# A change to a kernel

A Trainium2 kernel in raw Bass. Each change is traced through the code before it is run; then its result is given, and at the end why.

## The inputs

From the reference program:

~~~python
D_MODEL = 2048
BATCH = 1
SEQ = 256
DEPTH = 1
DEC_BATCH = 8
DEC_SEQ = 1
PAST_LEN = 2048
PAGE_SIZE = 128
S5_WIDTH = D_MODEL // 2
S5_GROUP = 16
S5_GROUPS = S5_WIDTH // S5_GROUP
S5_STATE = 64
HG_WIDTH = D_MODEL // 2
HG_HEAD_DIM = 128
HG_HEADS = HG_WIDTH // HG_HEAD_DIM
HG_CHUNK = 64
SPLIT_SIZES = (S5_WIDTH, HG_WIDTH, HG_WIDTH, HG_WIDTH, HG_WIDTH, D_MODEL, D_MODEL)
IN_COLS = sum(SPLIT_SIZES)
SPLIT_POINTS = tuple(np.cumsum(SPLIT_SIZES)[:-1].tolist())
N_GROUPS = 4
EXPERTS_PER_GROUP = 8
N_EXPERTS = N_GROUPS * EXPERTS_PER_GROUP
TOP_K = 2
D_EXPERT = 256
PLE_DIM = 256
DEEPNORM_ALPHA = (2 * DEPTH) ** 0.25
DEEPNORM_BETA = (8 * DEPTH) ** -0.25
LN_EPS = 1e-5
RMS_EPS = 1e-6
DT_MIN = 1e-3
DT_MAX = 1e-1
kernel_name = "s5_hgrn2_gated_parallel_hiermoe_decoder_step"
F32 = jnp.float32
~~~

The reference program's inputs, by name, type and shape:

~~~text
x_prompt: float32 [1, 256, 2048]
x_sample: float32 [8, 1, 2048]
p_prompt: float32 [1, 1, 256, 256]
p_sample: float32 [1, 8, 1, 256]
state_s5_re: float32 [1, 8, 64, 64]
state_s5_im: float32 [1, 8, 64, 64]
state_hgrn: float32 [1, 8, 8, 128, 128]
w_in: float32 [1, 2048, 9216]
s5_lambda_re: float32 [1, 64, 64]
s5_lambda_im: float32 [1, 64, 64]
s5_log_dt: float32 [1, 64]
s5_b_re: float32 [1, 64, 64, 16]
s5_b_im: float32 [1, 64, 64, 16]
s5_c_re: float32 [1, 64, 16, 64]
s5_c_im: float32 [1, 64, 16, 64]
s5_d: float32 [1, 1024]
s5_w_glu: float32 [1, 1024, 1024]
hg_lower_bounds: float32 [1, 1024]
hg_norm_gain: float32 [1, 128]
w_branch_a: float32 [1, 1024, 2048]
w_branch_b: float32 [1, 1024, 2048]
w_out: float32 [1, 2048, 2048]
ln1_gain: float32 [1, 2048]
ln1_bias: float32 [1, 2048]
w_group_router: float32 [1, 2048, 4]
b_group_router: float32 [1, 4]
w_expert_router: float32 [1, 2048, 32]
b_expert_router: float32 [1, 32]
w_exp_gate: float32 [1, 32, 2048, 256]
w_exp_up: float32 [1, 32, 2048, 256]
w_exp_down: float32 [1, 32, 256, 2048]
w_ple_proj: float32 [1, 256, 2048]
w_ple_gate: float32 [1, 2048, 2048]
ln2_gain: float32 [1, 2048]
ln2_bias: float32 [1, 2048]
~~~

## The kernel

This version passes the check below. Parts that the changes do not touch are left out, as marked.

~~~python
from contextlib import ExitStack
import numpy as np
import concourse.bass as bass
from concourse import mybir
F32 = mybir.dt.float32
F32R = mybir.dt.float32r
I32 = mybir.dt.int32
U32 = mybir.dt.uint32
ALU = mybir.AluOpType
ACT = mybir.ActivationFunctionType
AX_X = mybir.AxisListType.X
P = 128
D = 2048
KD = D // P
T = 256
NB = 8
NT = T + NB
HALF = 128
W = 1024
KW = W // P
NST = 32
HEADS = 8
HG = 4
GROUPS, EPG, FE = 4, 8, 256
NEXP = GROUPS * EPG
RM = 10
FILLERS = (40, 12)
FIXED = 8
# ... lines 29 to 67 left out
N_IN, N_GLU, N_BB, N_BA, N_O, N_END = 0, 72, 76, 84, 92, 108
SPLIT_IN = 8
def is_split(n):
    return n < 4 * SPLIT_IN or n >= N_GLU
def split_count(n):
    return n if n <= 4 * SPLIT_IN else (4 * SPLIT_IN if n <= N_GLU else n - N_GLU + 4 * SPLIT_IN)
def build(nc, t, outs):
    base = (nc.sbuf_base + 63) // 64 * 64
    end = nc.sbuf_usable_end
    R_CONST = base
    R_XT = R_CONST + 17920
    R_Z = R_XT + KD * NT * 4
    ZSZ = KW * NT * 4
    R_GAB = R_Z + 5 * ZSZ
    R_RAW = R_GAB + 2 * KD * NT * 4
    R_HI = R_RAW + RD * 8192
    R_AR = R_HI + RH * 8192
    assert R_AR + 59520 <= end
    used_const = [R_CONST]
    def at(name, off, shape, dt=F32):
        return nc.alloc_sbuf_tensor_at(name, shape, dt, offset=off)
    def const(name, shape, dt=F32):
        size = 4
        for s in shape[1:]:
            size *= s
        off = used_const[0]
        used_const[0] = off + (size + 31) // 32 * 32
        assert used_const[0] <= R_XT, name
# ... lines 96 to 101 left out
    maskJ, maskC, maskB = small[:, 0:4], small[:, 4:6], small[:, 6:8]
# ... lines 103 to 107 left out
    dskip = const("dskip", [P, KW])
    gnorm = const("gnorm", [P, 1])
    lbraw = const("lbraw", [P, KW])
    lb = const("lb", [P, KW])
    oml = const("oml", [P, KW])
# ... lines 113 to 115 left out
    fin = const("fin", [P, 2, NST])
    finT_at = used_const[0]
    finT = const("finT", [NST, 2, 128])
    ab = const("ab", [P, 2, NST])
    mag = const("mag", [P, NST])
# ... lines 121 to 124 left out
    XT = at("XT", R_XT, [P, KD, NT])
    U = at("U", R_Z, [P, KW, NT])
    Q = at("Q", R_Z + ZSZ, [P, KW, NT])
    FG = at("FG", R_Z + 2 * ZSZ, [P, KW, NT])
    IV = at("IV", R_Z + 3 * ZSZ, [P, KW, NT])
    G = at("G", R_Z + 4 * ZSZ, [P, KW, NT])
    GA = at("GA", R_GAB, [P, KD, NT])
    GB = at("GB", R_GAB + KD * NT * 4, [P, KD, NT])
    XH = at("XH", R_GAB, [P, KD, NT], F32R)
    XL = at("XL", R_GAB + KD * NT * 4, [P, KD, NT], F32R)
# ... lines 135 to 137 left out
    xtok = at("xtok", R_AR, [P, 3, D])
    Pr = at("Pr", R_AR, [P, NST, HALF])
    Pi = at("Pi", R_AR + 16384, [P, NST, HALF])
    BBT = at("BBT", R_AR + 32768, [P, 2, KW, 128])
    CT = at("CT", R_AR + 40960, [P, 2, KW, 128])
    wA = at("wA", R_AR + 49152, [P, 2, T])
    wB = at("wB", R_AR + 51200, [P, 2, T])
    ws = at("ws", R_AR + 53248, [P, 2, T])
    xst = at("xst", R_AR + 55296, [P, 2, 2, T])
    o = R_Z + 3 * ZSZ
    braw = at("braw", o, [P, 2, NST, 16])
    craw = at("craw", o + 4096, [P, 2, KW, 64])
    o = R_Z + 4 * ZSZ
    yblk = at("yblk", o, [P, 2, NST, 32])
# ... lines 152 to 157 stand in the diff
    o = R_AR + 49152
    parnat = at("parnat", o, [NST, 3, 128])
    snat = at("snat", o + 1536, [P, 2, 2, 128])
    dtn = at("dtn", o + 3584, [NST, 2])
    sT = at("sT", o + 3616, [P, 2, 256])
    ublk = at("ublk", o + 5664, [P, KW, 4, NB])
    st1 = at("st1", o + 6688, [P, 256])
    st2 = at("st2", o + 7712, [P, 256])
    assert o + 8736 <= R_AR + 59392
    PP = at("PP", R_AR, [P, HG, T])
    SS = at("SS", R_AR + 4096, [P, HG, T])
    kt = at("kt", R_AR + 8192, [P, 2, HG, T])
    qt = at("qt", R_AR + 16384, [P, 2, HG, T])
# ... lines 171 to 174 left out
    S0 = at("S0", R_AR + 41088, [P, HG, 128])
    stS = at("stS", R_AR + 43136, [P, 2, NB, 128])
    sktok = at("sktok", R_AR + 51328, [NB, HG * 128])
# ... lines 178 to 188 stand in the diff
    YBL = at("YBL", R_AR + 5 * ZSZ, [P, KW, NT], F32R)
    MH = at("MH", R_Z + ZSZ, [P, KD, NT], F32R)
    ML = at("ML", R_Z + 3 * ZSZ, [P, KD, NT], F32R)
    htok = at("htok", R_AR, [P, 3, D])
    wrr = at("wrr", R_AR + 40960, [P, KD, 36])
# ... lines 194 to 196 left out
    HT = at("HT", R_XT, [P, KD, NT])
    plebuf = at("plebuf", sigtmp_at, [P, 4, NT])
    atok = at("atok", R_Z, [P, 3, D])
    hH = at("hH", R_AR + 24576, [P, 2, KD, 128], F32R)
    hL = at("hL", R_AR, [P, 2, KD, 128], F32R)
    hS = at("hS", R_AR + 52384, [P, KD, 128], F32R)
    assert R_AR + 52384 + 8192 <= end
# ... lines 204 to 208 left out
    Xg = at("Xg", R_Z + 24576, [P, KD, 256])
# ... lines 210 to 215 left out
    ln2 = at("ln2", R_Z + 24576, [P, 2, D])
    ln2row = at("ln2row", finT_at, [16, 256])
    ynorm = at("ynorm", R_GAB, [P, 3, D])
    logT = at("logT", R_Z + 40960, [36, NT])
    wrb = at("wrb", R_AR + 43264, [P, KD, 36])
    lnrow = at("lnrow", R_AR + 45568, [KD, 2, 128])
# ... lines 222 to 259 left out
    ln1 = const("ln1", [P, 2, KD])
    lnk = const("lnk", [P, 2, KD])
# ... lines 262 to 267 left out
    flag = const("flag", [P, 1], I32)
    order = const("order", [P, NEXP], I32)
    with ExitStack() as ctx:
        def sem(name):
# ... lines 272 to 278 stand in the diff
        m_land = [sem(f"expert_chunk_landed{n}") for n in range(RM)]
        hi_done, lo_done, chunk_used = sem("high_done"), sem("low_done"), sem("chunk_used")
        acc_ready = sem("tile_summed")
        acc_read = [sem(f"bank{m}_read") for m in range(4)]
# ... lines 283 to 287 left out
        a_hi, a_lo, a_raw = sem("act_high"), sem("act_low"), sem("act_raw")
# ... lines 289 to 296 left out
        yt_ready, gelu_done = sem("y_ready"), sem("gelu_done")
        outT, st_out = sem("states_transposed"), sem("stores_done")
# ... lines 299 to 303 left out
        h_fin, h_done = sem("hg_final"), sem("hg_done")
# ... lines 305 to 325 left out
        def chunk(n):
# ... lines 327 to 329 left out
            if n < N_GLU:
                return view(t["w_in"], n % 4, n // 4, 4, 512)
            if n < N_BB:
                return view(t["s5_w_glu"], (n - N_GLU) % 2, (n - N_GLU) // 2, 4, 512)
            if n < N_BA:
                return view(t["w_branch_b"], (n - N_BB) % 2, (n - N_BB) // 2, 4, 512)
            if n < N_O:
                return view(t["w_branch_a"], (n - N_BA) % 2, (n - N_BA) // 2, 4, 512)
            return view(t["w_out"], (n - N_O) % 4, (n - N_O) // 4, 4, 512)
        def ahead_of(n):
# ... lines 340 to 346 stand in the diff
        steps = [0, 1, 1.75, 2.5, 3.25, 4, 4.75, 5.25, 5.75, 6.25, 6.75, 7.5, 8.25, 9, 9.75, 10.5]
        hg_quarter = {}
        for hg in range(2):
            for p, at_ in enumerate(steps):
# ... lines 351 to 400 left out
        def by_feature(x):
            return x.rearrange("p (k f) -> p f k", k=KD)
# ... lines 403 to 405 left out
        def summed(eng, blk, m):
# ... lines 407 to 409 left out
            for b0, n0, kqs in ((BLK_O, N_O, 4), (BLK_BA, N_BA, 2), (BLK_BB, N_BB, 2),
                                (BLK_GLU, N_GLU, 2), (BLK_IN, N_IN, 4)):
                if blk >= b0:
                    eng.wait_ge(chunk_used, n0 + kqs * (blk - b0 + 1))
# ... lines 414 to 416 left out
        def _(pe):
# ... lines 418 to 430 left out
            def mm3(out, wh, wl, xh, xl, start, stop):
                mm(out, wh, xh, start, False)
                mm(out, wh, xl, False, False)
# ... lines 434 to 441 stand in the diff
                                               ident[0:tn, 0:tn])
                last.then_inc(misc_ready, 1)
            def dense_chunk(n, blk, nk, kq, last_kq, xh, xl, xraw, slot, hslot, ahead=None):
                for m in range(4):
# ... lines 446 to 449 left out
                    for k in range(nk):
                        cols = slice(k * 512 + m * 128, k * 512 + (m + 1) * 128)
                        first, stop = kq == 0 and k == 0, last_kq and k == nk - 1
                        kx = kq * nk + k
                        if xh is None:
                            ins = mm(bank[m][:, 0:NT], raw[:, slot, cols], xraw[:, kx], first, stop)
                        else:
                            ins = mm3(bank[m][:, 0:NT], hi[:, hslot, cols], lo[:, slot, cols],
                                      xh[:, kx], xl[:, kx], first, stop)
                    if last_kq and m < 3:
                        ins.then_inc(acc_ready, 1)
                ins.then_inc(chunk_used, 1)
            def s5_b(tau):
                k, j = divmod(tau, 4)
                rows = slice(32 * j, 32 * j + 32)
                if tau >= 2:
                    pe.wait_ge(bu_read, tau - 1)
                for ri in range(2):
                    last = mm(bank[4 + tau % 2][:, ri * T:(ri + 1) * T], BBT[rows, ri, k, :],
                              U[rows, k, 0:T], True, True)
                last.then_inc(bu_ready, 1)
            ybank = {}
            def s5_c(tau):
                k, j = divmod(tau, 4)
# ... lines 474 to 476 left out
                pe.wait_ge(xt_ready, tau + 1)
# ... lines 478 to 486 left out
            def hgrn(hg, p):
# ... lines 488 to 502 left out
                if p <= 7:
                    if p:
                        pe.wait_ge(h_q, 7 * hg + p)
                    else:
                        pe.wait_ge(bu_read, NST)
                    for hp in range(2):
# ... lines 509 to 511 left out
                        for q in range(4):
                            hh, c = 2 * hp + q // 2, q % 2
                            cs = slice(c * 128, (c + 1) * 128)
# ... lines 515 to 570 left out
            for c in range(N_GLU):
# ... lines 572 to 619 left out
                if c == S5_END:
                    s5_c(NST - 2)
                    s5_c(NST - 1)
                    pe.wait_ge(yt_ready, KW)
# ... lines 624 to 645 left out
            def dense(n0, n1, blk0, kqs, xh, xl, after=None, parts=(0, 0)):
                for n in range(n0, n1):
                    kq, blk = (n - n0) % kqs, blk0 + (n - n0) // kqs
                    if n - n0 < parts[1]:
                        pe.wait_ge(a_lo, parts[0] + kq)
# ... lines 651 to 658 left out
            pe.wait_ge(a_lo, 3)
# ... lines 660 to 685 left out
            def to_tokens(name, src, ready):
                def go(j):
                    pe.wait_ge(ready, j + 1)
# ... lines 689 to 707 left out
            def fixed_counts():
                b = side("fixed")
                pe.wait_ge(oh_ready, 2)
                for tt, (t0, tn) in enumerate(TOK):
                    cs = slice(tt * FIXED, (tt + 1) * FIXED)
# ... lines 713 to 718 left out
            def counts():
                b = side("rank")
                pe.wait_ge(oh_ready, 3)
                for tt, (t0, tn) in enumerate(TOK):
                    cs = slice(tt * NEXP, (tt + 1) * NEXP)
# ... lines 724 to 738 left out
            def ple_gate(cb, kq):
                c = m_at["pg", cb, kq]
                m_landed(pe, c)
                if cb == 0 and kq == 0:
                    pe.wait_ge(ht_done, KD)
# ... lines 744 to 962 left out
        def _(sp):
            cc = t["consts"]
            def small_inputs():
# ... lines 966 to 979 left out
                sp.dma_start(small[:, :], cc[:, C_MJ:C_MJ + 24]).then_inc(s_const, 16)
                sp.dma_start(rowsel[:, :, :], cc[0:HG, C_RS:C_RS + 512].rearrange("p (h n) -> p h n", h=HG)).then_inc(
                    s_const, 16)
# ... lines 983 to 990 stand in the diff
                    s_x[i], 16)
            sp.dma_start(dtn[:, :], t["s5_log_dt"][0].rearrange("(t g) -> t g", g=2)).then_inc(s_par, 16)
            for i, n in enumerate(("s5_lambda_re", "s5_lambda_im")):
                sp.dma_start(parnat[:, i, :], t[n][0].rearrange("(t g) n -> t (g n)", g=2)).then_inc(s_par, 16)
            for n in range(N_END):
                if n == 3:
                    small_inputs()
                if n >= RD:
                    sp.wait_ge(chunk_used, n - RD + 1)
# ... lines 1000 to 1002 left out
            def slot_free(c):
                if c >= RM:
                    sp.wait_ge(m_used, c - RM + 1)
                elif c < 4:
                    sp.wait_ge(a_lo, 9)
                elif c < 8:
                    sp.wait_ge(chunk_used, N_END - RD + c - 4 + 1)
                else:
                    sp.wait_ge(chunk_used, N_END - RH + c - 8 + 1)
# ... lines 1012 to 1061 left out
            def store_rows(again):
                for tt, (t0, tn) in enumerate(TOK):
                    dst = outs[0][0, t0:t0 + tn, :] if tt < 2 else outs[1].rearrange("b a d -> (b a) d")
                    for half in range(2 if tt < 2 else 1):
                        cs = slice(1024 * half, 1024 * (half + 1)) if tt < 2 else slice(0, D)
                        sp.wait_ge(f_out, 6 * again + (2 * tt + half + 1 if tt < 2 else 6))
                        sp.dma_start(dst[:, cs], ynorm[0:tn, tt, cs]).then_inc(y_out, 16)
# ... lines 1069 to 1079 left out
        def _(pool):
            def state_view(x, h):
                return x[0, :, h].rearrange("b k v -> k b v")
            for k in range(KD):
                side_read(pool, ("x", k))
                nc.gpsimd.tensor_tensor(XL[:, k, :], XT[:, k, :], XH[:, k, :].bitcast(F32),
                                        ALU.subtract).then_inc(xt_done, 1)
            pool.wait_ge(trig_done, 3)
            for n, w in enumerate(LEVELS[:-1]):
                cr = Pr[:, :, w - 1:w].to_broadcast([P, NST, w])
                ci = Pi[:, :, w - 1:w].to_broadcast([P, NST, w])
                for i, (dst, x, y, op) in enumerate(((Pr, cr, ci, ALU.subtract), (Pi, ci, cr, ALU.add))):
                    tmp = ptmp[:, :, 0:w]
                    new = dst[:, :, w:2 * w]
                    nc.gpsimd.tensor_tensor(tmp, Pr[:, :, 0:w], x, ALU.mult).then_inc(tab_part, 1)
                    nc.gpsimd.tensor_tensor(new, Pi[:, :, 0:w], y, ALU.mult).then_inc(tab_part, 1)
                    pool.wait_ge(tab_part, 4 * n + 2 * i + 2)
                    nc.gpsimd.tensor_tensor(new, tmp, new, op).then_inc(tab_done, 2)
                    pool.wait_ge(tab_done, 4 * n + 2 * i + 2)
            pool.wait_ge(outT, 1)
            for ri in range(2):
                pool.dma_start(outs[2 + ri].rearrange("a b (t g) n -> (a b t) (g n)", g=2),
                               finT[:, ri, :]).then_inc(st_out, 16)
            pool.wait_ge(outT, 2)
            for ri in range(2):
                pool.dma_start(outs[5 + ri][0].rearrange("(r b) (t g) n -> (b t) r (g n)", r=2, g=2),
                               xs[:, ri, :].rearrange("p (r n) -> p r n", r=2)).then_inc(st_out, 16)
            pool.wait_ge(xt_used, NST)
            for h in range(2):
                pool.dma_start(stS[:, h % 2], state_view(t["state_hgrn"], h)).then_inc(h_stq[h % 2], 16)
            for h in range(HEADS):
# ... lines 1111 to 1114 left out
                    pool.wait_ge(misc_ready, misc[("o", hg, hh)][0] + 1)
                    pool.wait_ge(h_sto[h % 2], 16 * (h // 2 + 1))
                    pool.dma_start(stS[:, h % 2], state_view(t["state_hgrn"], h + 2)).then_inc(h_stq[h % 2], 16)
                if hh == HG - 1:
# ... lines 1119 to 1125 stand in the diff
            pool.wait_ge(chunk_used, N_BA)
            with nc.allow_non_contiguous_dma(reason="router columns, a feature on each partition"):
                pool.dma_start(wrr[:, :, 0:4], t["w_group_router"][0].rearrange("(k p) g -> p k g", p=P)).then_inc(
                    r_ld, 16)
# ... lines 1130 to 1136 left out
            pool.wait_ge(st_out, 16 * 4)
            for i, n in enumerate(("ln2_gain", "ln2_bias")):
                pool.dma_start(ln2row[8 * i:8 * i + 8, :], t[n][0].rearrange("(r n) -> r n", r=8)).then_inc(ln2_ld, 16)
            pool.wait_ge(chunk_used, N_END)
# ... lines 1141 to 1146 left out
            pool.wait_ge(st_out, 16 * 6)
# ... lines 1148 to 1150 left out
        def _(act):
# ... lines 1152 to 1155 left out
            for k in range(KD):
                b, read = side(("x", k))
                nc.scalar.activation(XH[:, k, :], b[:, 0:NT], ACT.Copy).then_inc(xh_done, 1)
                if k == 7:
                    act.wait_ge(landed[0], 16)
                    nc.scalar.activation(hi[:, 0, :], raw[:, 0, :], ACT.Copy).then_inc(hi_done, 1)
            act.wait_ge(s_par, 48)
            nc.scalar.activation(dtn[:, :], dtn[:, :], ACT.Exp).then_inc(dt_exp, 1)
            def high(n):
                s = split_count(n)
                act.wait_ge(landed[n % RD], 16 * (n // RD + 1))
                if s >= RH:
                    prev = n - RH if n - RH >= N_GLU or n < N_GLU else 4 * SPLIT_IN - RH + (n - N_GLU)
                    act.wait_ge(chunk_used, prev + 1)
                nc.scalar.activation(hi[:, s % RH, :], raw[:, n % RD, :], ACT.Copy).then_inc(hi_done, 1)
            def hgrn(hg, p):
                if p == 0:
                    for n, name in enumerate((("v", hg, 0), ("v", hg, 1), ("sv", hg), ("sk", hg))):
                        b, read = side(name)
                        if n < 2:
                            nc.scalar.activation(vtok[:, n].rearrange("p h v -> p (h v)"), b[:, :],
                                                 ACT.Copy).then_inc(read, 1)
                        else:
                            nc.scalar.activation((svtok, sktok)[n - 2][:, :], b[0:NB, :], ACT.Copy).then_inc(
                                read, 1)
                if p == 8:
                    for c in range(2):
                        b, read = side(("k", hg, c))
                        nc.scalar.activation(ktok[:, c].rearrange("p h v -> p (h v)"), b[:, :],
                                             ACT.Copy).then_inc(read, 1)
                if p == 9:
                    b, read = side(("S", hg, 0))
                    nc.scalar.activation(S0[:, :, :].rearrange("p h v -> p (h v)"), b[:, :],
                                         ACT.Copy).then_inc(read, 1)
                if 11 <= p <= 14:
                    hh = p - 11
                    b, read = side(("o", hg, hh))
                    nc.scalar.activation(O4[:, hh, :], b[:, 0:NT], ACT.Copy)
                    nc.scalar.activation(sq[:, hh, :], b[:, 0:NT], ACT.Square).then_inc(read, 1)
# ... lines 1195 to 1200 stand in the diff
                    high(c + 1)
                if c == 1:
                    act.wait_ge(ang_ready, 1)
# ... lines 1204 to 1207 left out
                if c == 2:
                    act.wait_ge(ang_ready, 2)
                    nc.scalar.activation(Pi[:, :, 0], par[:, 4], ACT.Sin).then_inc(trig_done, 1)
                    nc.scalar.activation(Pr[:, :, 0], par[:, 5], ACT.Sin).then_inc(trig_done, 1)
                if c == 5 or c == 6:
                    for ri in range(2):
                        for half in range(2):
                            b, read = side((c, ri, half))
                            dst = (BBT, CT)[c - 5][:, ri, half * 4:half * 4 + 4, :].rearrange("p k n -> p (k n)")
                            nc.scalar.activation(dst, b[:, :], ACT.Copy,
                                                 scale=-1.0 if c == 6 and ri else 1.0).then_inc(read, 1)
                if c == 7:
                    b, read = side("s")
                    nc.scalar.activation(sT[:, :, :].rearrange("p r n -> p (r n)"), b[:, :], ACT.Copy).then_inc(
                        read, 1)
                if c == S5_END + 1:
                    act.wait_ge(yt_ready, KW)
# ... lines 1225 to 1230 stand in the diff
                        summed(act, blk, m)
                        src = bank[m][:, 0:NT]
                        z, j = J // KW, J % KW
                        if z in (1, 4):
                            n = (z == 4) * KW + j
# ... lines 1236 to 1240 left out
                        if z == 5 and j == 0:
                            act.wait_ge(chunk_used, 4 * SPLIT_IN)
                        dst = (U, Q, FG, IV, G)[z][:, j] if z < 5 else (
# ... lines 1244 to 1257 stand in the diff
                    high(ahead)
                if N_GLU < n <= N_BB and n % 2 == 0:
                    js = slice(4 * ((n - N_GLU) // 2 - 1), 4 * ((n - N_GLU) // 2))
                    bulk(YAH[:, js, :], U[:, js, :], (a_raw, (n - N_GLU) // 2))
                if N_BA < n <= N_O and n % 2 == 0:
                    js = slice(4 * ((n - N_BA) // 2 - 1), 4 * ((n - N_BA) // 2))
                    bulk(MH[:, js, :], GA[:, js, :], (a_raw, 2 + (n - N_BA) // 2))
                if n < N_BB and n % 2 == 1:
                    blk, b0 = (n - N_GLU) // 2, BLK_GLU
                    for m in range(4):
                        summed(act, BLK_GLU + blk, m)
                        k = 2 * KW + 4 * blk + m
# ... lines 1270 to 1272 left out
                if n == N_O:
                    for k in range(2):
                        b, read = side(f"p{k}")
                        nc.scalar.activation(pT[:, k, :], b[:, 0:NT], ACT.Copy).then_inc(read, 1)
                def to_htok(j):
                    for tt, (t0, tn) in enumerate(TOK):
                        b, read = side(("h", j, tt))
                        act.wait_ge(stat_done, 3 * j + tt + 1)
                        nc.scalar.activation(by_feature(htok[0:tn, tt, :])[:, 32 * j:32 * j + 32, :],
                                             b[0:tn, :].rearrange("p (f k) -> p f k", k=KD),
                                             ACT.Copy).then_inc(read, 1)
# ... lines 1284 to 1288 left out
                if n == N_END - 1:
                    to_htok(3)
                    act.wait_ge(logT_done, 1)
                    nc.scalar.activation(logT[:, :], bank[7][0:36, 0:NT], ACT.Copy).then_inc(logT_read, 1)
# ... lines 1293 to 1305 left out
            nc.scalar.activation(hS[0:NB], by_k(htok[0:NB, 2, :]), ACT.Copy).then_inc(h_high, 1)
            for tt in range(2):
                nc.scalar.activation(hH[:, tt], by_k(htok[:, tt, :]), ACT.Copy).then_inc(h_high, 1)
# ... lines 1309 to 1324 left out
            def slots(rnd, g):
                b, read = side(("st", rnd, g))
                nc.scalar.activation(SelT[:, g % 2, :], b[:, 0:NT], ACT.Copy).then_inc(read, 1)
# ... lines 1328 to 1334 left out
            def gather(rnd, blk, u):
                b, read = side(("ga", rnd, blk, u))
                n = 128 * len(BLOCKS[rnd][blk])
                for k in range(2 * u, 2 * u + 2):
                    cs = slice(k % 2 * 256, k % 2 * 256 + n)
# ... lines 1340 to 1342 left out
            def store(rnd, g):
                for nb in range(4):
# ... lines 1345 to 1351 left out
                    nc.scalar.activation(outh[:, nb % 2, :], bank[nb][:, :], ACT.Copy).then_inc(out_high, 1)
# ... lines 1353 to 1355 left out
            def turn(rnd, g):
                b, read = side(("hid", rnd, g))
                nc.scalar.activation(hidT[:, :, :].rearrange("p j s -> p (j s)"), b[:, 0:256], ACT.Copy).then_inc(
# ... lines 1359 to 1385 left out
            def norm_rows(again):
                for r in range(8):
# ... lines 1388 to 1390 left out
                    nc.scalar.activation(ln2[:, r // 4, (r % 4) * 512:(r % 4 + 1) * 512], b[:, :],
                                         ACT.Copy).then_inc(read, 1)
# ... lines 1393 to 1406 left out
        def _(dve):
# ... lines 1408 to 1410 left out
            def link(ins):
                count[0] += 1
                ins.then_inc(chain, 1)
            def settle():
                dve.wait_ge(chain, count[0])
# ... lines 1416 to 1419 left out
            def low(n):
                s = split_count(n)
                dve.wait_ge(hi_done, s + 1)
                v.tensor_tensor(lo[:, n % RD, :], raw[:, n % RD, :], hi[:, s % RH, :].bitcast(F32),
                                ALU.subtract).then_inc(lo_done, 1)
# ... lines 1425 to 1460 left out
            def params_2():
# ... lines 1462 to 1482 left out
                link(v.tensor_tensor(par[:, 12], par[:, 12], par[:, 13], ALU.subtract))
# ... lines 1484 to 1487 left out
            def input_matrix():
                zr = par[:, 10].unsqueeze(2).to_broadcast([P, NST, 16])
                zi = par[:, 12].unsqueeze(2).to_broadcast([P, NST, 16])
                dve.wait_ge(s_bc, 16 * 6)
                for ri, (x, y, op) in enumerate(((0, 1, ALU.subtract), (1, 0, ALU.add))):
# ... lines 1493 to 1501 left out
            def output_matrix():
                for ri in range(2):
                    for half in range(2):
                        side_read(dve, (5, ri, half))
                for ri in range(2):
                    dst = yblk[:, ri].rearrange("p t c -> p (t c)").rearrange("p (k g n) -> p k g n", g=2, n=64)
# ... lines 1508 to 1514 stand in the diff
                cr = Pr[:, :, w - 1:w].to_broadcast([P, NST, w])
# ... lines 1516 to 1531 stand in the diff
                b, read = side("bus")
                def bt(x):
                    return x.rearrange("p (b t) -> p b t", b=NB)
                ar = ab[:, 0].unsqueeze(1).to_broadcast([P, NB, NST])
                ai = ab[:, 1].unsqueeze(1).to_broadcast([P, NB, NST])
                for ri, (x, y, op) in enumerate(((ar, ai, ALU.subtract), (ai, ar, ALU.add))):
# ... lines 1538 to 1542 left out
                    link(v.tensor_tensor(xs[:, ri].rearrange("p (b t) -> p t b", b=NB),
                                         st1[:, :].rearrange("p (b t) -> p t b", b=NB),
                                         b[:, ri * 256:(ri + 1) * 256].rearrange("p (t b) -> p t b", b=NB),
# ... lines 1546 to 1548 left out
            def s5(tau):
                dve.wait_ge(bu_ready, tau + 1)
                bu = bank[4 + tau % 2][:, :].rearrange("p (r h t) -> p r h t", r=2, h=2)
                x = xst[:, tau % 2]
                def tab(tb):
                    return tb[:, tau, :].unsqueeze(1).to_broadcast([P, 2, HALF])
                for ri in range(2):
                    pa, pb = tab(Pr), tab(Pi)
# ... lines 1557 to 1561 left out
                dve.wait_ge(bu_read, tau + 1)
                link(v.tensor_tensor(wA[:, 0], wA[:, 0], wB[:, 1], ALU.add))
                link(v.tensor_tensor(wA[:, 1], wA[:, 1], wB[:, 0], ALU.subtract))
                settle()
                if tau >= 2:
                    dve.wait_ge(xt_used, tau - 1)
# ... lines 1568 to 1583 left out
                dve.wait_ge(xt_ready, tau + 1)
                settle()
                link(v.tensor_copy(fin[:, :, tau], x[:, :, T - 1]))
            def s5_y(k):
# ... lines 1588 to 1592 left out
                if k == KW - 1:
# ... lines 1594 to 1596 left out
                    v.memset(told, 0.0).then_inc(yt_ready, KW)
# ... lines 1598 to 1655 left out
            def hgrn(hg, p):
                H0 = hg * HG
                if p == 0:
                    for m in range(4):
                        dve.wait_ge(acc_read[m], 6)
                    if hg == 0:
                        lower_bounds()
                        dve.wait_ge(xt_used, NST)
# ... lines 1664 to 1670 left out
                    if hg:
                        dve.wait_ge(st_out, 16 * 5)
# ... lines 1673 to 1678 left out
                if 1 <= p <= 7:
                    if p < 7:
                        level(hg, p + 1)
                    else:
                        dve.wait_ge(h_sc, 16 * hg + 14)
                        v.tensor_tensor(kt[:, 0], kk[:, :, 0:T], SS[:, :, :], ALU.mult).then_inc(h_kts, 1)
# ... lines 1685 to 1729 left out
                if p == 15:
                    for hh in range(HG):
                        b, read = side(("rb", hg, hh))
                        h = H0 + hh
                        v.scalar_tensor_tensor(out=O4[:, hh, :], in0=O4[:, hh, :], scalar=gnorm[:, 0:1],
                                               in1=b[:, 0:NT], op0=ALU.mult, op1=ALU.mult).then_inc(read, 1)
                        side_read(dve, ("rb", hg, hh))
                        link(v.tensor_tensor(G[:, h, :], G[:, h, :], O4[:, hh, :], ALU.mult))
                    settle()
                    if hg == 1:
                        v.memset(told, 0.0).then_inc(h_done, 1)
            for c in range(N_GLU):
                if c + 1 < 4 * SPLIT_IN:
                    low(c + 1)
                if c == 0:
                    dve.wait_ge(dt_exp, 1)
                    v.tensor_copy(parnat[:, 2, :].rearrange("t (g n) -> t g n", g=2),
                                  dtn[:, :].unsqueeze(2).to_broadcast([NST, 2, 64])).then_inc(dt_wide, 1)
                if c == 1:
                    params_1()
                    dve.wait_ge(s_vec, 48)
                    v.tensor_tensor(lbraw[:, :], lbraw[:, :], lbraw[:, :], ALU.subtract).then_inc(lb_diff, 1)
# ... lines 1752 to 1756 left out
                if c == 5:
                    output_matrix()
                if c == 8:
# ... lines 1760 to 1767 stand in the diff
                        s5_y(tau // 4 - 1)
                if c == S5_END:
                    s5_y(KW - 1)
                    b, read = side("fin")
                    v.tensor_copy(finT[:, :, :].rearrange("p r n -> p (r n)"), b[0:NST, 0:256]).then_inc(read, 1)
                    side_read(dve, "fin")
                    v.memset(told, 0.0).then_inc(outT, 1)
                    b, read = side("xso")
                    v.tensor_copy(xs[:, :, :].rearrange("p r n -> p (r n)"), b[:, :]).then_inc(read, 1)
                    side_read(dve, "xso")
# ... lines 1778 to 1783 stand in the diff
                        J = 4 * blk + m
                        n = (blk >= 8) * KW + J % KW
# ... lines 1786 to 1797 stand in the diff
                b, read = side("log")
                for tt, (t0, tn) in enumerate(TOK):
                    link(v.scalar_tensor_tensor(out=logit[0:tn, tt, :], in0=wall[0:tn, 0, :],
                                                scalar=nmr[0:tn, tt:tt + 1], in1=wall[0:tn, 1, :],
# ... lines 1802 to 1819 left out
                v.tensor_tensor(gex[:, :, :], logit[:, :, 0:4], gmx[:, :, 0:1].to_broadcast([P, 3, 4]),
                                ALU.subtract).then_inc(gm_neg, 1)
# ... lines 1822 to 1824 left out
                last = v.tensor_tensor(oh[:, :, :], iota[:, 0:4].unsqueeze(1).to_broadcast([P, 3, 4]),
# ... lines 1826 to 1828 left out
            def experts_of_tokens():
# ... lines 1830 to 1841 left out
                v.tensor_tensor(rsm[:, :, 0], emx[:, :, 1], emx[:, :, 0], ALU.subtract).then_inc(e_diff, 1)
# ... lines 1843 to 1975 left out
            for n in range(N_GLU, N_END):
                for ahead in ahead_of(n):
                    low(ahead)
                if N_GLU < n <= N_BB and n % 2 == 0:
                    i = (n - N_GLU) // 2
                    js = slice(4 * i - 4, 4 * i)
                    dve.wait_ge(a_hi, 3 + i)
                    v.tensor_tensor(YAL[:, js, :], U[:, js, :], YAH[:, js, :].bitcast(F32),
                                    ALU.subtract).then_inc(a_lo, 1)
                if N_BA < n <= N_O and n % 2 == 0:
                    i = (n - N_BA) // 2
                    js = slice(4 * i - 4, 4 * i)
                    dve.wait_ge(a_hi, 5 + i)
                    v.tensor_tensor(ML[:, js, :], GA[:, js, :], MH[:, js, :].bitcast(F32),
                                    ALU.subtract).then_inc(a_lo, 1)
# ... lines 1991 to 2006 left out
                if N_BA <= n < N_O and n % 2 == 1:
# ... lines 2008 to 2013 left out
                    js = slice(4 * blk, 4 * blk + 4)
                    for m in range(4):
                        dve.wait_ge(acc_read[m], BLK_BA + blk + 1)
                    v.tensor_tensor(GA[:, js, :], GA[:, js, :], GB[:, js, :], ALU.add).then_inc(a_raw, 1)
# ... lines 2018 to 2029 left out
                if n == N_O:
                    b, read = side("lnk")
                    dve.wait_ge(r_ld, 64)
                    v.tensor_copy(lnk[:, :, :].rearrange("p i k -> p (i k)"), b[:, 0:2 * KD]).then_inc(read, 1)
# ... lines 2034 to 2077 left out
            def h_low(tt, half):
                ks = slice(8 * half, 8 * half + 8)
                v.tensor_tensor(hL[:, tt, ks], by_k(htok[:, tt, :])[:, ks], hH[:, tt, ks].bitcast(F32),
                                ALU.subtract).then_inc(split_done, 1)
            def h_lows():
                dve.wait_ge(h_high, 3)
                dve.wait_ge(misc_ready, misc["ga", 0, 0, 7][0] + 1)
                v.tensor_tensor(hS[32:32 + NB], by_k(htok[0:NB, 2, :]), hS[0:NB].bitcast(F32),
                                ALU.subtract).then_inc(split_done, 1)
# ... lines 2087 to 2112 left out
            def ple_add(cb):
                for tt, (t0, tn) in enumerate(TOK):
                    b, read = side(("ple", cb, tt))
                    cs = slice(cb * 512, (cb + 1) * 512)
                    v.tensor_tensor(atok[0:tn, tt, cs], atok[0:tn, tt, cs], b[0:tn, :], ALU.add).then_inc(read, 1)
# ... lines 2118 to 2133 left out
            def scatter(rnd, g, nb):
                for tt, (t0, tn) in enumerate(TOK):
                    b, read = side(("sc", rnd, g, nb, tt))
                    cs = slice(nb * 512, (nb + 1) * 512)
                    v.tensor_tensor(atok[0:tn, tt, cs], atok[0:tn, tt, cs], b[0:tn, :], ALU.add).then_inc(read, 1)
# ... lines 2139 to 2141 left out
            def store(rnd, g, nb):
                dve.wait_ge(out_high, 4 * (first_group[rnd] + g) + nb + 1)
                v.tensor_tensor(outl[:, nb % 2, :], bank[nb][:, :], outh[:, nb % 2, :].bitcast(F32),
                                ALU.subtract).then_inc(out_low, 1)
# ... lines 2146 to 2223 left out
            def final_norm(again):
# ... lines 2225 to 2238 left out
                for tt, (t0, tn) in enumerate(TOK):
                    for step in range(2):
                        for half in range(2):
                            cs = slice(1024 * half, 1024 * (half + 1))
                            if step == 0:
                                v.scalar_tensor_tensor(out=ynorm[0:tn, tt, cs], in0=atok[0:tn, tt, cs],
                                                       scalar=mv[0:tn, tt, 0:1], in1=ln2[0:tn, 0, cs],
                                                       op0=ALU.subtract, op1=ALU.mult).then_inc(gained, 1)
# ... lines 2247 to 2281 left out
~~~

## The check

Each version is built for the chip and then run in the instruction-level simulator with its race detector on. The run must end, and the outputs must be finite and agree with the reference within bounds. A version can fail by a data race, a semaphore race, a deadlock, NaN or inf, wrong values, a read of memory that it has not written, or a refusal by the build. The simulator fills memory that was never written with NaN and refuses most reads of bytes that still belong to an earlier tile.

## Change 1, to the kernel above

~~~diff
--- before.py
+++ after.py
@@ -152,6 +152,7 @@
     o = R_Z + ZSZ
     ptmp = at("ptmp", o, [P, NST, 64])
     o = R_Z + 2 * ZSZ
+    ptmp2 = at("ptmp2", o, [P, NST, 64])
     bbz = at("bbz", o, [P, 2, NST, 16])
     btmp = at("btmp", o + 4096, [P, NST, 16])
     par = at("par", o + 6144, [P, 16, NST])
@@ -178,11 +179,11 @@
     svtok = at("svtok", R_AR + 53376, [NB, HG * 128])
     svblk = at("svblk", R_AR + 55424, [NB, NB, 128])
     Sf = at("Sf", R_AR + 4096, [P, HG, 128])
-    O4 = at("O4", R_AR + 8192, [P, HG, NT])
-    sq = at("sq", R_AR + 12448, [P, HG, NT])
+    O4 = at("O4", R_AR + ZSZ, [P, HG, NT])
+    sq = at("sq", R_AR + 28672, [P, HG, NT])
     rr = at("rr", R_AR + 24576, [HG, 2, NT])
     YGH = at("YGH", R_AR, [P, KW, NT], F32R)
-    YGL = at("YGL", R_AR + ZSZ, [P, KW, NT], F32R)
+    YGL = at("YGL", R_AR + 6 * ZSZ, [P, KW, NT], F32R)
     YAH = at("YAH", R_AR + 2 * ZSZ, [P, KW, NT], F32R)
     YAL = at("YAL", R_AR + 3 * ZSZ, [P, KW, NT], F32R)
     YBH = at("YBH", R_AR + 4 * ZSZ, [P, KW, NT], F32R)
@@ -272,7 +273,7 @@
             return ctx.enter_context(nc.semaphore(name))
         bank = [ctx.enter_context(nc.psum_tensor(f"bank{n}", [P, 512], F32)) for n in range(8)]
         s_const, s_id, s_vec = sem("const_loaded"), sem("identity_loaded"), sem("vectors_loaded")
-        s_x = [sem("x_left_loaded"), sem("x_right_loaded")]
+        s_x = [sem("x_quarter0_loaded"), sem("x_quarter1_loaded"), sem("x_right_loaded")]
         s_par, s_bc = sem("s5_params_loaded"), sem("s5_bc_loaded")
         ln_ld, p_ld, r_ld, ln2_ld = sem("ln1_loaded"), sem("p_loaded"), sem("router_loaded"), sem("ln2_loaded")
         landed = [sem(f"chunk_landed{s}") for s in range(RD)]
@@ -340,7 +341,7 @@
             return (n + 1,) if n + 1 < N_END else ()
         s5_at = {}
         for tau in range(NST):
-            c = 12 + 2 * tau if tau < 10 else 32 + (tau - 10) * 4 // 5
+            c = 13 + 2 * tau if tau < 10 else 32 + (tau - 10) * 4 // 5
             s5_at.setdefault(c, []).append(tau)
         S5_END = 32 + 21 * 4 // 5 + 1
         hg_at = {}
@@ -434,8 +435,8 @@
                 return mm(out, wl, xh, False, stop)
             pe.wait_ge(s_id, 16)
             for k in range(KD):
-                if k % (KD // 2) == 0:
-                    pe.wait_ge(s_x[k // (KD // 2)], 48)
+                if k in (0, 4, 8):
+                    pe.wait_ge(s_x[k // 4], 48)
                 b = side(("x", k))
                 for tt, (t0, tn) in enumerate(TOK):
                     last = nc.tensor.transpose(b[:, t0:t0 + tn], xtok[0:tn, tt, k * 128:(k + 1) * 128],
@@ -983,8 +984,7 @@
                 sp.dma_start(masks[:, :, :], cc[:, C_MASK:C_END].rearrange("p (h n) -> p h n", h=8)).then_inc(
                     s_const, 16)
             sp.dma_start(ident[:, :], cc[:, C_ID:C_ID + 128]).then_inc(s_id, 16)
-            for i in range(2):
-                cs = slice(i * D // 2, (i + 1) * D // 2)
+            for i, cs in enumerate((slice(0, D // 4), slice(D // 4, D // 2), slice(D // 2, D))):
                 sp.dma_start(xtok[:, 0:2, cs], t["x_prompt"][0][:, cs].rearrange("(t p) d -> p t d", p=P)).then_inc(
                     s_x[i], 32)
                 sp.dma_start(xtok[0:NB, 2, cs], t["x_sample"].rearrange("b a d -> (b a) d")[:, cs]).then_inc(
@@ -1119,7 +1119,7 @@
                     pool.wait_ge(h_fin, hg + 1)
                     pool.dma_start(outs[4][0, 0, hg * HG:(hg + 1) * HG].rearrange("h k v -> k h v"),
                                    Sf[:, :, :]).then_inc(st_out, 16)
-            pool.wait_ge(a_lo, 3)
+            pool.wait_ge(chunk_used, N_BB)
             pool.dma_start(ptok[:, 0:2, :], t["p_prompt"][0, 0].rearrange("(t p) c -> p t c", p=P)).then_inc(
                 p_ld, 16)
             pool.dma_start(ptok[0:NB, 2, :], t["p_sample"][0].rearrange("b a c -> (b a) c")).then_inc(p_ld, 32)
@@ -1195,6 +1195,9 @@
                 if p == 14:
                     act.wait_ge(h_ms, hg + 1)
                     nc.scalar.activation(rr[:, 1, :], rr[:, 0, :], ACT.Sqrt).then_inc(h_sqrt, 1)
+            def bulk(xh, xraw, ready):
+                act.wait_ge(*ready)
+                nc.scalar.activation(xh, xraw, ACT.Copy).then_inc(a_hi, 1)
             for c in range(N_GLU):
                 blk = c // 4
                 if c + 1 < 4 * SPLIT_IN:
@@ -1225,6 +1228,12 @@
                     nc.scalar.activation(U[:, :, :], U[:, :, :], ACT.Gelu_apprx_tanh).then_inc(gelu_done, 1)
                 for hg, p in hg_at.get(c, []):
                     hgrn(hg, p)
+                    if (hg, p) == (1, 13):
+                        act.wait_ge(st_out, 16 * 6)
+                        for i in range(2):
+                            bulk(YGH[:, 4 * i:4 * i + 4, :], U[:, 4 * i:4 * i + 4, :], (gelu_done, 1))
+                if c == N_GLU - 1:
+                    high(N_GLU)
                 if c % 4 == 3:
                     for m in range(4):
                         J = blk * 4 + m
@@ -1244,14 +1253,6 @@
                             GA[:, J - 5 * KW] if J < 5 * KW + KD else GB[:, J - 5 * KW - KD])
                         nc.scalar.activation(dst, src, ACT.Copy if z in (0, 3) else ACT.Sigmoid).then_inc(
                             acc_read[m], 1)
-            def bulk(xh, xraw, ready):
-                act.wait_ge(*ready)
-                nc.scalar.activation(xh, xraw, ACT.Copy).then_inc(a_hi, 1)
-            high(N_GLU)
-            act.wait_ge(h_done, 1)
-            act.wait_ge(st_out, 16 * 6)
-            for i in range(2):
-                bulk(YGH[:, 4 * i:4 * i + 4, :], U[:, 4 * i:4 * i + 4, :], (gelu_done, 1))
             bulk(YBH[:, :, :], G[:, :, :], (h_done, 1))
             for n in range(N_GLU, N_END):
                 for ahead in ahead_of(n):
@@ -1508,7 +1509,7 @@
                     for g in range(2):
                         last = v.tensor_scalar(dst[:, :, g, :], craw[:, ri], maskC[:, g:g + 1], None, ALU.mult)
                 last.then_inc(blk_ready, 1)
-            def last_powers(i):
+            def last_powers(i, steps):
                 w = LEVELS[-1]
                 if i == 0:
                     dve.wait_ge(tab_done, 4 * (len(LEVELS) - 1))
@@ -1516,16 +1517,20 @@
                 ci = Pi[:, :, w - 1:w].to_broadcast([P, NST, w])
                 dst, x, y, op = ((Pr, cr, ci, ALU.subtract), (Pi, ci, cr, ALU.add))[i]
                 new = dst[:, :, w:2 * w]
-                link(v.tensor_tensor(ptmp[:, :, :], Pr[:, :, 0:w], x, ALU.mult))
-                link(v.tensor_tensor(new, Pi[:, :, 0:w], y, ALU.mult))
-                settle()
-                link(v.tensor_tensor(new, ptmp[:, :, :], new, op))
-                settle()
+                if 0 in steps:
+                    link(v.tensor_tensor(ptmp2[:, :, :], Pr[:, :, 0:w], x, ALU.mult))
+                if 1 in steps:
+                    link(v.tensor_tensor(new, Pi[:, :, 0:w], y, ALU.mult))
+                    settle()
+                if 2 in steps:
+                    link(v.tensor_tensor(new, ptmp2[:, :, :], new, op))
+                    settle()
             def spread_u():
                 for m in range(4):
                     dve.wait_ge(acc_read[m], 2)
                 for j in range(4):
-                    last = v.tensor_scalar(ublk[:, :, j, :], U[:, :, T:NT], maskJ[:, j:j + 1], None, ALU.mult)
+                    last = v.tensor_tensor(ublk[:, :, j, :], U[:, :, T:NT],
+                                           maskJ[:, j:j + 1].unsqueeze(2).to_broadcast([P, KW, NB]), ALU.mult)
                 last.then_inc(ublk_ready, 1)
             def sample_states():
                 side_read(dve, "s")
@@ -1760,8 +1765,11 @@
                     spread_u()
                 if c == 9:
                     sample_states()
-                if c in (10, 11):
-                    last_powers(c - 10)
+                    last_powers(0, (0, 1, 2))
+                if c == 10:
+                    last_powers(1, (0,))
+                if c == 12:
+                    last_powers(1, (1, 2))
                 for tau in s5_at.get(c, []):
                     s5(tau)
                     if tau % 4 == 1 and tau > 4:
@@ -1778,6 +1786,14 @@
                     v.memset(told, 0.0).then_inc(outT, 1)
                 for hg, p in hg_at.get(c, []):
                     hgrn(hg, p)
+                    if (hg, p) == (1, 13):
+                        for i in range(2):
+                            js = slice(4 * i, 4 * i + 4)
+                            dve.wait_ge(a_hi, 1 + i)
+                            v.tensor_tensor(YGL[:, js, :], U[:, js, :], YGH[:, js, :].bitcast(F32),
+                                            ALU.subtract).then_inc(a_lo, 1)
+                if c == N_GLU - 1:
+                    low(N_GLU)
                 blk = c // 4
                 if c % 4 == 3 and blk in (2, 3, 8, 9):
                     for m in range(4):
@@ -1786,12 +1802,6 @@
                         dve.wait_ge(sig_ready, n + 1)
                         v.tensor_tensor((Q, G)[blk >= 8][:, J % KW, :], bank[m][:, 0:NT], sigtmp[:, n % 2, :],
                                         ALU.mult).then_inc(acc_read[m], 1)
-            low(N_GLU)
-            for i in range(2):
-                js = slice(4 * i, 4 * i + 4)
-                dve.wait_ge(a_hi, 1 + i)
-                v.tensor_tensor(YGL[:, js, :], U[:, js, :], YGH[:, js, :].bitcast(F32),
-                                ALU.subtract).then_inc(a_lo, 1)
             dve.wait_ge(a_hi, 3)
             v.tensor_tensor(YBL[:, :, :], G[:, :, :], YBH[:, :, :].bitcast(F32), ALU.subtract).then_inc(a_lo, 1)
             def groups_of_tokens():
~~~

### Trace

1. The hunks in order.
- `ptmp2`, [P,32,64], is placed at R_Z+2*ZSZ, over `bbz`, `btmp`, `par`.
- `O4` moves to R_AR+ZSZ, `sq` to R_AR+28672, `YGL` to R_AR+6*ZSZ.
- `s_x` becomes three semaphores.
- `s5_at` starts at 13 instead of 12.
- PE waits `s_x` at k = 0, 4, 8.
- SP loads x in three column slices.
- Pool's wait before `ptok` changes from `a_lo` 3 to `chunk_used` N_BB.
- ACT's `bulk` is defined earlier. The two YGH copies run inside `(1, 13)` without the `h_done` wait, and `high(N_GLU)` runs at c = 71.
- `last_powers` is divided into steps over c = 9, 10, 12.
- `spread_u` uses `tensor_tensor` with a broadcast mask.
- DVE's YGL subtractions run inside `(1, 13)`, and `low(N_GLU)` runs at c = 71.

2. x loads. Slices 0:512, 512:1024 and 1024:2048 increment `s_x[0]`, `s_x[1]`, `s_x[2]` by 32 and then 16. PE waits 48 at k=0 (index 0), k=4 (index 1) and k=8 (index 2). Column k*128 lies in the matching slice: k=3 ends at 512, k=7 at 1024, k=15 at 2048. The full total of 48 needs both DMAs. This closes.

3. `ptmp2`. ZSZ is 8*264*4 = 8448 and `ptmp2` is 32*64*4 = 8192 bytes, so it fits the FG slot. It covers `bbz` (0..4096), `btmp` (4096..6144) and `par` (6144..8192). Is one still needed at c=9? ACT reads `par[:, 4]` and `par[:, 5]` before `trig_done`. Pool waits `trig_done` 3 before it raises `tab_done`, and `last_powers(0, ...)` waits `tab_done`. `output_matrix` waits `side_read(dve, (5, ri, half))`, so the BBT transposes have been evacuated at c=5. The printed uses are closed.

4. The steps. At c=9, step 0 writes `ptmp2`, step 1 writes `Pr[64:128]`, `settle()`, step 2 combines, `settle()`. At c=10, `ptmp2` is rewritten with Pr*ci. At c=12, `Pi[64:128]` is written and `settle()` waits for the whole chain, including the c=10 link. Step 2 then reads both. The first `s5(0)` is at c=13, after the last settle. At c=11 DVE writes Q over the old `ptmp`, and nothing now needs `ptmp` there. FG receives J=16..19 from ACT at c=19, each after PE's last product into its bank in chunk 19. PE needs `low(19)`, issued by DVE at c=18 after the c=12 settle. This closes.

5. S5 schedule. tau 0..9 land on c = 13, 15, ..., 31 and tau 10 on 32, so the order is kept. At c=15 DVE runs `s5(1)` and then evacuates block 3. PE needs that evacuation only at c=16, and chunk 15's low part was issued at c=14. No cycle shows; PE's use of `s5_at` is in lines left out.

6. `spread_u`. `maskJ[:, j:j+1].unsqueeze(2)` is [P,1,1], broadcast to [P,8,8]. U, the mask and `ublk` are SBUF operands on all 128 partitions starting at partition 0, so no quadrant mismatch arises. The values equal the old per-partition multiply.

7. Early chunk 72. `split_count(72)` is 32, so `high` and `low` use the same slots and counts as before, now inside c=71. SP fills raw slot 72%RD after `chunk_used` 73-RD. PE does not need block 17's evacuation for that. ACT still copies before DVE subtracts (`hi_done` 33). This closes.

8. O4 and sq. O4 is 4*264*4 = 4224 bytes, 8448..12672, inside `kt` (8192..16384). The old O4 already covered 8192 upwards at p=11. `sq` takes 28672..32896 and `rr` ends at 26688, so they are disjoint. Which of the buffers of lines 171-174 lies under `sq` is left out.

9. YGH early. It covers 0..8448, up against O4's start. PP and SS lie below, with Sf at 4096..6144. Is Sf's store finished? ACT waits `st_out` 96: four S5 stores plus two Sf stores, and Pool issues the last Sf store after `h_fin` 2. So that read is closed. A hang would follow if `h_fin` 2 came from a DVE step after `(1, 13)`, since DVE there waits `a_hi`, which ACT raises only after `st_out` 96. The line that raises `h_fin` is left out.

10. YGL. Its bytes are 50688..59136. `stS` is 43136..51328: slot 0 is 43136..47232, slot 1 is 47232..51328. The overlap with slot 1 is 50688..51328, 640 bytes: the last 128 bytes of b=6 and all of b=7. Slot `h % 2` = 1 holds head 7, hg 1, hh 3. `sktok` (51328..53376), `svtok` (53376..55424) and most of `svblk` (55424..59520) lie under YGL too.

11. Who still reads slot 1? Pool waits for `misc[("o", hg, hh)]` before refilling `stS[:, h % 2]`, which indicates that the "o" product reads the sample states. ACT evacuates "o" hh at `hh = p - 11`: p=13 takes hh=2 and p=14 takes hh=3. The new DVE write follows `hgrn(1, 13)` and waits only `a_hi` 1. ACT raises that after its own p=13, `gelu_done` 1 and `st_out` 96. None of these printed events consumes ("o", 1, 3). The removed sequence had `act.wait_ge(h_done, 1)`, and `h_done` follows p=15, which uses all four heads.

12. Could `st_out` 96 order it? Pool's printed wait on "o" stands with the refill of head `h + 2`, so at most it covers ("o", 1, 1). The Sf store waits `h_fin` 2, the prompt's final state. Neither names ("o", 1, 3). An order would have to come from DVE or Pool lines left out. If PE multiplies hh=3 at its p=14, its read of `stS[:, 1, 7]` and DVE's write of `YGL[:, 0:4]` are unordered. Engines run independently and the Trainium skill's overview calls unsynchronised concurrent access a hazard.

13. DVE's count order: `a_hi` 1 and 2 for YGH, 3 for YBH, and `a_lo` 1, 2, 3 likewise, as before. GLU needs YGL. Pool's new wait, `chunk_used` 76, means that all GLU chunks are done with YGL before `ptok` lands. If `ptok` lies in YGL's new bytes this guards it; its address is left out.

14. Weighing. The power table, x loads, mask and counts close. The open place is YGL, placed over the tail of head 7's states and written one step before ACT takes ("o", 1, 3), with `h_done` removed. A race there is the likeliest fault; a cycle through `h_fin` or head 7's state update is the second. Lines left out could order both, so confidence is moderate. The forecast is a data race between PE's read of `stS` and DVE's write of `YGL`.

Verdict before the run: it fails with a data race (chance of passing: 45 in 100).

### Result

The version failed with a data race.

~~~text
RaceCondition: Single-core race (core 0)
READ(stS_117) without proper synchronization with prior op WRITE(YGL_126) which is DVE instruction #1013, but this READ is only synchronized with DVE instructions through #1012.
Prior Instruction I-29784 : DVE TensorTensor wait:S[act_high]>=1 out=[dt.float32r@YGL_126_set:[[2112, 128], [1, 1056]]] in=[dt.float32@U_72_set:[[2112, 128], [1, 1056]], dt.float32@YGH_125_set:[[2112, 128], [1, 1056]]] op=AluOpType.subtract  update:S[act_low]++1
Current Instruction I-3373 :  PE Matmult out=[dt.float32@bank6_set+262:[[512, 128], [1, 1]]] in=[dt.float32@Q_73_set+2110:[[2112, 128], [1, 1]], dt.float32@stS_117_set+1792:[[2048, 128], [1, 128]]] start_tensor_calc=True stop_tensor_calc=True tile_size=(128, 128) tile_position=(0, 0) 
~~~

## Trying a fix

Steps 10 to 12 found it: PE's I-3373 reads `stS_117` at 1792, slot 1, b=6, with head 7's Q, after DVE's #1013 write to `YGL_126`. The write must follow every "o" product; DVE's p=15 does, through "rb", and also protects `sktok`, `svtok` and `svblk`.

~~~diff
--- before.py
+++ after.py
@@ -1787,5 +1787,5 @@
                 for hg, p in hg_at.get(c, []):
                     hgrn(hg, p)
-                    if (hg, p) == (1, 13):
+                    if (hg, p) == (1, 15):
                         for i in range(2):
                             js = slice(4 * i, 4 * i + 4)
~~~

After `hgrn(1, 15)` DVE has taken the four "rb" results, which rest on all four "o" products, so the state reads are ordered before `YGL`. YGH stays early, and `a_lo` 1 and 2 still precede YBL's 3. The remaining risks are the stored state of head 7, whose wait on `h_sto` is left out, and an overlap under `sq` or `ptok` that the first race hid. Chance of passing: 83 in 100.

The patched version passed the check.

The run confirms that with the subtractions after `hgrn(1, 15)` the race is gone and no further fault shows; the patched version was not run on a chip. It cures the fault and keeps the new address and the early `YGH` copies, but gives up the `YGL` subtractions beside steps 14 and 15. "The write must follow every "o" product" is too wide: `stS` calls for the products that read slot 1's tail and for anything else that reads it, such as a store of head 7's state. That "rb" orders them rested on left-out lines.

## Why change 1 failed

The rule comes from the code's addresses and the message: where two buffers share bytes, the later buffer's write must be ordered after every use of the shared bytes under the earlier one. Before the change `YGL` ended at byte 16896 of the arena, clear of `stS`, and its write also stood behind `act.wait_ge(h_done, 1)`. A chip could be harmed: the Trainium skill's overview calls unsynchronised concurrent access a real hazard, and an overwritten state would give wrong head 7 outputs.

The trace in hindsight. The forecast was right, with the reported pair named. Steps 10 to 12 decided it, and they hold. Step 11 guessed at the hidden PE product and step 12 could not exclude an order in left-out lines; the message settles both. The possible cycle through `h_fin` in steps 9 and 14 did not occur: the DVE subtraction in the message waits for a count that ACT raises only after `st_out` 96, and it had been issued. The passing run of the patched version shows that the checker accepts `YGL` over slot 1's tail, `sktok`, `svtok` and `svblk` once its write follows p = 15, and the address of `sq` from step 8.

To carry over. When a write is moved ahead of a completion wait such as `h_done`, or its buffer is moved, compute the buffer's byte range against every buffer still read or written in the last steps of that phase, and find for each overlap an order, by semaphore waits, through a chain of them or by an explicit drain, that puts the write after every use of the shared bytes.
